# A change to a kernel

A Trainium2 kernel in Tile for eight cores. Each change is traced through the code before it is run; then its result is given, and at the end why.

## The inputs

From the reference program:

~~~python
D_MODEL = 1024
BATCH = 1
SEQ = 512
DEPTH = 2
N_MIXERS = 2
D_FF = ((8 * D_MODEL // 3 + 127) // 128) * 128
HALF_STEP = 0.5
RMS_EPS = 1e-6
MASK_VALUE = -1e30
NSA_HEAD_DIM = 64
NSA_HEADS = D_MODEL // NSA_HEAD_DIM
NSA_KV_HEADS = NSA_HEADS // 4
NSA_GROUP = NSA_HEADS // NSA_KV_HEADS
CMP_BLOCK = 32
CMP_STRIDE = 16
CMP_HIDDEN = NSA_HEAD_DIM
SEL_BLOCK = 64
N_SELECT = 16
WINDOW = 512
Q_BLOCK = 32
FORCED_SCORE = 1e4
NSA_IN = NSA_HEADS * NSA_HEAD_DIM + 6 * NSA_KV_HEADS * NSA_HEAD_DIM + 3 * NSA_HEADS
RWKV_HEAD_DIM = 64
RWKV_HEADS = D_MODEL // RWKV_HEAD_DIM
DECAY_LORA = max(32, int(round(1.8 * D_MODEL ** 0.5 / 32)) * 32)
AAA_LORA = max(32, int(round(1.8 * D_MODEL ** 0.5 / 32)) * 32)
GATE_LORA = max(32, int(round(0.6 * D_MODEL ** 0.8 / 32)) * 32)
GN_EPS = 64e-5
RWKV_IN = 3 * D_MODEL + DECAY_LORA + AAA_LORA + GATE_LORA
kernel_name = 'hybrid_nsa_rwkv7_macaron_sandwich'
_first_inputs = setup_float32
_narrow_inputs = setup_float32
~~~

The reference program's inputs, by name, type and shape, before any split over the cores:

~~~text
x: bfloat16 [1, 512, 1024]
ffn1_norm_pre: bfloat16 [2, 1024]
ffn1_w_gu: bfloat16 [2, 1024, 5632]
ffn1_w_down: bfloat16 [2, 2816, 1024]
ffn1_norm_post: bfloat16 [2, 1024]
mix_norm_pre: bfloat16 [2, 1024]
nsa_w_in: bfloat16 [1, 1024, 2608]
nsa_pe_k: bfloat16 [1, 32, 64]
nsa_w_ck1: bfloat16 [1, 32, 64, 64]
nsa_w_ck2: bfloat16 [1, 64, 64]
nsa_pe_v: bfloat16 [1, 32, 64]
nsa_w_cv1: bfloat16 [1, 32, 64, 64]
nsa_w_cv2: bfloat16 [1, 64, 64]
nsa_w_out: bfloat16 [1, 1024, 1024]
rwkv_mu: bfloat16 [1, 6, 1024]
rwkv_w_in: bfloat16 [1, 1024, 3360]
rwkv_w0: bfloat16 [1, 1024]
rwkv_w_w2: bfloat16 [1, 64, 1024]
rwkv_a0: bfloat16 [1, 1024]
rwkv_w_a2: bfloat16 [1, 64, 1024]
rwkv_w_g2: bfloat16 [1, 160, 1024]
rwkv_k_k: bfloat16 [1, 1024]
rwkv_k_a: bfloat16 [1, 1024]
rwkv_r_k: bfloat16 [1, 16, 64]
rwkv_gn_w: bfloat16 [1, 1024]
rwkv_gn_b: bfloat16 [1, 1024]
rwkv_w_out: bfloat16 [1, 1024, 1024]
mix_norm_post: bfloat16 [2, 1024]
ffn2_norm_pre: bfloat16 [2, 1024]
ffn2_w_gu: bfloat16 [2, 1024, 5632]
ffn2_w_down: bfloat16 [2, 2816, 1024]
ffn2_norm_post: bfloat16 [2, 1024]
~~~

## The kernel

This version passes the check below. Parts that the changes do not touch are left out, as marked.

~~~python
import math
import ml_dtypes
import numpy as np
import concourse.bass as bass
import concourse.tile as tile
from concourse import mybir
ACT = mybir.ActivationFunctionType
ALU = mybir.AluOpType
AX = mybir.AxisListType
BF = mybir.dt.bfloat16
F32 = mybir.dt.float32
NEG = -1e30
S = 512
HT = 256
NCH = S // HT
J = HT // 8
NP = HT // 128
FS = 352
MT = [(0, 128), (128, 128), (256, 96)]
RMS_EPS = 1e-6
GN_EPS = 64e-5
LN2 = math.log(2.0)
# ... lines 23 to 40 left out
LIMIT = [2, 2, 2, 2, 2, 2]
def _bf(a):
    return np.ascontiguousarray(np.asarray(a, np.float32).astype(ml_dtypes.bfloat16))
def _constants():
# ... lines 45 to 58 left out
    blk = (r[:, None] // 16 == r[None, :] // 16).astype(np.float32)
    both = lambda m: np.concatenate([m, m], 0)
    scan = np.ones((128, HT), np.float32)
    scan[:, ::64] = 0.0
# ... lines 63 to 77 left out
    def krows(p, branch):
        rows = np.zeros((9, len(p)), np.float32)
        rows[branch] = 1.0
        for j in range(3):
            rows[3 + 2 * j] = (p // 256) * 256
            rows[4 + 2 * j] = p % 256
        return rows
# ... lines 85 to 97 left out
def kernel(tc: tile.TileContext, ins: dict, outs: list) -> None:
# ... lines 99 to 104 left out
    GR = [list(range(8))]
    pid = nc.partition_id()
    out = outs[0]
    V, A, T = nc.vector, nc.scalar, nc.tensor
    from contextlib import ExitStack
    with ExitStack() as es:
        pool = es.enter_context(tc.sbuf_pool(name="keep", bufs=1))
        work = es.enter_context(tc.sbuf_pool(name="work", bufs=2))
        psum = es.enter_context(tc.psum_pool(name="psum", bufs=1))
        def keep(name, shape, dt=BF):
            return pool.tile(shape, dt, name=name)
        def wk(tag, shape, dt=BF, bufs=2):
            return work.tile(shape, dt, name=tag, tag=tag, bufs=bufs)
        def ps(shape, dt=F32):
            return psum.tile(shape, dt, name="ps", tag="ps", bufs=5)
        warm = psum.tile([128, 512], F32, name="warm", tag="warm", bufs=1)
        def keep_warm(us):
            for _ in range(int(us / 0.131)):
                T.matmul(warm[:, 0:256], ident, first[:, 0:256], start=True, stop=True)
        def px(shape, dt=F32):
            return psum.tile(shape, dt, name="px", tag="px", bufs=2)
        A.preload_act_table_set("natural_log_exp_and_others")
        ld = nc.sync.dma_start
        hold, tasks, clock, srcs, ready_flags, done_states, pool_work, tbase = [None], [], [0.0], {}, set(), [], [], [0.0]
        def add_task(gen, ready, prio, done):
            tasks.append([ready, prio, gen, done])
        wr = keep("wr", [128, 8, 3 * 128 + 288])
        xs = wr[:].rearrange("p k f -> p (k f)")[0:64, 1024:2048]
        RW = 3 * 128 + 288
# ... lines 134 to 140 left out
        GI = {}
# ... lines 142 to 148 left out
        def paced(inst):
            if gates:
                tc.add_manual_dep(inst.ins, gates[-1].name,
                                  mybir.DependencyInfo(mybir.DependencyClass.Sync, mybir.DependencyReason.DATA),
                                  reason="paced load")
        def load_gu(l, w, half):
            if half == 0:
                wgu[l, w] = pool.tile([128, 8, 2 * FS], BF, name=f"wgu{l}{w}", tag=f"wgu{w}", bufs=1)
            src = ins[f"ffn{w}_w_gu"][l]
            paced(ld(out=wgu[l, w][:, :, half * FS:(half + 1) * FS],
                     in_=src[:, bass.ds(pid * FS + half * 2816, FS)].rearrange("(k p) f -> p k f", p=128)))
        def load_dn(l, w):
            wdn[l, w] = pool.tile([128, 3, 1024], BF, name=f"wdn{l}{w}", tag=f"wdn{w}", bufs=1)
            src = ins[f"ffn{w}_w_down"][l]
            paced(ld(out=wdn[l, w][:, 0:2, :], in_=src[0:256, :].rearrange("(m p) d -> p m d", p=128)))
            paced(ld(out=wdn[l, w][0:96, 2, :], in_=src[256:352, :]))
# ... lines 165 to 173 left out
        def con(n):
            o, w = off[n]
            return big[:, o:o + w]
        ident = first[:, 0:128]
        mean1024 = first[:, 128:256]
        NW = 128 + 6 * 64 + 6
        wn = pool.tile([128, 8, NW], BF, name="wn", tag="wn", bufs=1)
# ... lines 181 to 187 left out
        wck = pool.tile([128, 32, 128], BF, name="wck", tag="wck", bufs=1)
# ... lines 189 to 201 left out
        def load_nsa_rest():
            paced(ld(out=wck[0:64, :, 0:64], in_=ins["nsa_w_ck1"][0].rearrange("l d c -> d l c")))
            paced(ld(out=wck[64:128, :, 64:128], in_=ins["nsa_w_cv1"][0].rearrange("l d c -> d l c")))
            paced(ld(out=wc2[0:64, :], in_=ins["nsa_w_ck2"][0]))
            paced(ld(out=wc2[64:128, :], in_=ins["nsa_w_cv2"][0]))
            paced(ld(out=per[:, 0:64], in_=ins["nsa_pe_k"][0]))
            paced(ld(out=per[:, 64:128], in_=ins["nsa_pe_v"][0]))
            paced(ld(out=wno[:], in_=ins["nsa_w_out"][0]))
# ... lines 210 to 214 left out
        RI = {}
# ... lines 216 to 218 left out
        def load_rkv():
            for j in range(3):
                paced(ld(out=wr[:, :, 128 * j:128 * j + 128],
                         in_=rin[:, bass.ds(pid * 128 + 1024 * j, 128)].rearrange("(k p) f -> p k f", p=128)))
        def load_lora():
            paced(ld(out=wr[:, :, 384:672], in_=rin[:, 3072:3360].rearrange("(k p) f -> p k f", p=128)))
            paced(ld(out=mu[:], in_=ins["rwkv_mu"][0]))
            for k in list(RI)[:6]:
                paced(ld(out=rrow[RI[k]:RI[k] + 1, :], in_=ins[k][:, :]))
            paced(ld(out=rrow[6:7, :], in_=ins["rwkv_r_k"][0].rearrange("h n -> (h n)").unsqueeze(0)))
        def load_rest():
            paced(ld(out=wl2[0:64, :], in_=ins["rwkv_w_w2"][0]))
            paced(ld(out=wl2[64:128, :], in_=ins["rwkv_w_a2"][0]))
            paced(ld(out=wg2[:, 0, :], in_=ins["rwkv_w_g2"][0, 0:128, :]))
            paced(ld(out=wg2[0:32, 1, :], in_=ins["rwkv_w_g2"][0, 128:160, :]))
            paced(ld(out=wro[:], in_=ins["rwkv_w_out"][0]))
            add_task(rwkv_prepare(), clock[0] + 20.0, (0, 0), lambda: ready_flags.add("rwkv"))
        def ffn_loads(l, w):
            return [lambda: load_gu(l, w, 0), lambda: load_gu(l, w, 1), lambda: load_dn(l, w)]
        f2, f1b, f2b = ffn_loads(0, 2), ffn_loads(1, 1), ffn_loads(1, 2)
        LOADS = {("norm", 0, 0): [load_nsa_rest], ("norm", 0, 1): f2[0:2], ("ag", 1, 1): [f2[2], load_rkv, load_lora, load_rest],
                 ("norm", 1, 0): f1b[0:2], ("norm", 1, 1): f1b[2:3], ("norm", 2, 1): f2b[0:2], ("norm", 3, 0): f2b[2:3]}
        def loads_at(*key):
            for f in LOADS.get(key, []):
                f()
        agb = [keep(f"agb{c}", [128, 8, 8 * J]) for c in range(NCH)]
        a2d = [keep(f"a2d{c}", [128, 8, 8 * J]) for c in range(NCH)]
        NSEM = 2 * NCH * 6
# ... lines 247 to 249 left out
        def next_sem():
            sem_i[0] += 1
            return cc.sems[sem_i[0] - 1]
        def bc_tok(g):
            return g.unsqueeze(2).to_broadcast([128, 8, J])
        def v3(t):
            return t.rearrange("p (d j) -> p d j", j=J)
# ... lines 257 to 298 left out
        def gain(k, l):
            if k.startswith("ffn") and k.endswith("post"):
                w = 0 if k.startswith("ffn1") else 1
                return ghalf[:, :, 2 * w + l]
            return gt[:, :, GI[k, l]]
        def rstd_of(sq, tag):
            pm = px([128, J])
            for d in range(8):
                T.matmul(pm[:], mean1024, sq[:, J * d:J * d + J], start=d == 0, stop=d == 7)
            ln = wk("ln" + tag, [128, J], F32)
            A.activation(ln[:], pm[:], ACT.Ln, bias=RMS_EPS)
            rs = wk("rs" + tag, [128, J], F32)
            A.activation(rs[:], ln[:], ACT.Exp, scale=-0.5)
            return rs[:].unsqueeze(1).to_broadcast([128, 8, J])
# ... lines 313 to 325 left out
        def a2a_send(c, src):
            sem = next_sem()
            inc = cc.remote_dma_broadcast_einops(a2d[c][:], src[:], remote_sem=sem, rearrange="R p S f -> S p R f")
            cc.wait_inc(sem, inc, acquire=[a2d[c][:]])
# ... lines 330 to 347 left out
        def final_send(c):
            hb = wk(f"hb{c}", [128, HT], BF, bufs=1)
            G = HT // 128
# ... lines 351 to 365 left out
        def uview(c, k, first=False):
            if first:
                return uc[:, k, 1 + HT * c:1 + HT * (c + 1)]
            return agb[c][:, :, J * k:J * k + J]
        evac_i = [0]
        def evac(o, i, scale=None):
            evac_i[0] += 1
            if evac_i[0] % 2:
                if scale is None:
                    A.copy(o, i)
                else:
                    A.mul(o, i, scale)
            else:
                if scale is None:
                    V.tensor_copy(o, i)
                else:
                    V.tensor_scalar(o, i, scale, None, op0=ALU.mult)
# ... lines 383 to 401 left out
        def ffn(l, w, c):
            W, D = wgu[l, w], wdn[l, w]
# ... lines 404 to 423 left out
            while l == 1 and w == 2 and c == 0 and "out4" not in ready_flags:
                yield 0.0, 0.4
            srcs[c] = yield from project_out(c, lambda d: [(D[:sz, m, 128 * d:128 * d + 128], hT[:sz, m, :])
                                                for m, (o, sz) in enumerate(MT)])
            yield 0.6, 1.2
# ... lines 429 to 455 left out
        def nsa(c):
            q = qaug[c]
            lo = c * HT
            def proj(col, dst):
                for k in range(8):
                    last_mm[0] = T.matmul(dst, wn[:, k, col:col + 128], uview(c, k), start=k == 0, stop=k == 7).ins
                    if k % 4 == 3:
                        yield 0.52, 0.0
# ... lines 464 to 478 left out
            evac(kcvc[:, lo:lo + HT], pc[:])
            yield 0.0, 0.0
            V.tensor_copy(uc[:, :, 1 + lo:1 + lo + HT].rearrange("p k (r j) -> p k r j", j=J),
                          agb[c][:].rearrange("p r (k j) -> p k r j", j=J))
            for tt in range(2):
                kb = 2 * c + tt
                pv = ps([128, 134])
                for k in range(8):
                    T.matmul(pv[:], uc[:, k, 1 + lo + 128 * tt:129 + lo + 128 * tt], wn[:, k, 384:518], start=k == 0, stop=k == 7)
                evac(vsel[0][:, kb, 0:64], pv[:, 0:64])
                evac(vsel[1][:, kb, 0:64], pv[:, 64:128])
                ge = wk("ge", [128, 6], F32)
                A.activation(ge[:], pv[:, 128:134], ACT.Exp, scale=-1.0)
                V.tensor_scalar(ge[:], ge[:], 1.0, None, op0=ALU.add)
                V.reciprocal(ngate[:, kb, :], ge[:])
            yield 1.2, 0.0
            while "nsa" not in ready_flags:
                yield 0.0, 0.4
            vcmp = vcmps[c]
            n0, n1 = max(16 * c - 1, 0), 16 * c + 15
            nn = n1 - n0
            ph = ps([128, 16])
            for i in range(32):
                st = 16 * n0 + i
                T.matmul(ph[:, 0:nn], wck[:, i, :], kcvc[:, st:st + 16 * (nn - 1) + 1:16], start=i == 0, stop=i == 31)
            ce = wk("ce", [128, 16], F32)
            A.activation(ce[:, 0:nn], ph[:, 0:nn], ACT.Exp, scale=-1.0, bias=pbias[:, 1:2])
            V.tensor_scalar(ce[:, 0:nn], ce[:, 0:nn], 1.0, None, op0=ALU.add)
            V.reciprocal(ce[:, 0:nn], ce[:, 0:nn])
            V.scalar_tensor_tensor(hid[:, n0:n1], ph[:, 0:nn], pbias[:, 0:1], ce[:, 0:nn], op0=ALU.add, op1=ALU.mult)
            yield 0.9, 1.3
            pkc = ps([64, 16])
            T.matmul(pkc[:, 0:nn], wc2[0:64, :], hid[0:64, n0:n1], start=True, stop=True)
            V.tensor_copy(kaug[0][0:64, n0:n1], pkc[:, 0:nn])
            pvc = ps([32, 64])
            T.matmul(pvc[0:n1, :], hid[64:128, 0:n1], wc2[64:128, :], start=True, stop=True)
            V.tensor_copy(vcmp[0:n1, 0:64], pvc[0:n1, :])
            yield 0.3, 0.4
            nm = wk("nm", [128, 2, 2, 3], BF, bufs=1)
            for qt in range(2):
                nk = (2 * c + qt + 1) * 128
                for h in range(2):
                    yield 0.15 if qt + h else 0.0, 0.0
                    lhs = q[0:73, h, 128 * qt:128 * qt + 128]
                    p0 = ps([128, 32])
                    T.matmul(p0[:, 0:n1], lhs, kaug[0][:, 0:n1], start=True, stop=False)
                    T.matmul(p0[:, 0:n1], ident, con("mc")[:, 32 * (2 * c + qt):32 * (2 * c + qt) + n1],
                             start=False, stop=True)
                    V.tensor_reduce(nm[:, qt, h, 0:1], p0[:, 0:n1], AX.X, ALU.max, negate=True)
                    for b in (1, 2):
                        p1 = ps([128, S])
                        T.matmul(p1[:, 0:nk], lhs, kaug[b][:, 0:nk], start=True, stop=False)
                        T.matmul(p1[:, nk - 128:nk], ident, con("tri_qk"), start=False, stop=True)
                        V.tensor_reduce(nm[:, qt, h, b:b + 1], p1[:, 0:nk], AX.X, ALU.max, negate=True)
                        yield 0.2, nk / 960 - 0.1
            yield 0.2, 0.9
            pn = ps([3, 2, HT], BF)
            for qt in range(2):
                for h in range(2):
                    T.transpose(pn[:, h, 128 * qt:128 * qt + 128], nm[:, qt, h, :], ident)
            V.tensor_copy(q[64:67, :, :], pn[:])
            yield 0.3, 0.5
            pc0 = ps([32, 2, HT])
            T.matmul(pc0[0:n1], kaug[0][:, 0:n1], q[:], start=True, stop=False)
            T.matmul(pc0[0:n1], ident[0:32, 0:n1],
                     con("mct")[0:32, lo:lo + HT].unsqueeze(1).to_broadcast([32, 2, HT]), start=False, stop=True)
            pcb = wk("pcb", [32, 2, HT], BF, bufs=1)
            A.activation(pcb[0:n1], pc0[0:n1], ACT.Exp)
            prob = {}
            for kb in range(2 * c + 2):
                q0 = 128 if kb == 2 * c + 1 else 0
                for b in (1, 2):
                    p2 = ps([128, 2, HT])
                    diag = kb >= 2 * c
                    T.matmul(p2[:, :, q0:HT], kaug[b][:, 128 * kb:128 * kb + 128], q[:, :, q0:HT],
                             start=True, stop=not diag)
                    if diag:
                        d0 = 128 * (kb - 2 * c)
                        T.matmul(p2[:, :, d0:d0 + 128], ident,
                                 con("tri_kq").unsqueeze(1).to_broadcast([128, 2, 128]), start=False, stop=True)
                    pr = wk(f"pr{kb}{b}", [128, 2, HT], BF, bufs=1)
                    A.activation(pr[:, :, q0:HT], p2[:, :, q0:HT], ACT.Exp)
                    yield 0.5 if q0 == 0 else 0.35, 0.0
                    prob[kb, b] = pr
            yield 0.2, 0.9
            oT = wk("oT", [128, HT])
            o1s = []
            for qt in range(2):
                qg = 2 * c + qt
                po = ps([128, 2, 3, 65])
                for h in range(2):
                    T.matmul(po[:, h, 0, :], pcb[0:n1, h, 128 * qt:128 * qt + 128], vcmp[0:n1, :], start=True, stop=True)
                    for b in (1, 2):
                        for kb in range(qg + 1):
                            T.matmul(po[:, h, b, :], prob[kb, b][:, h, 128 * qt:128 * qt + 128],
                                     vsel[b - 1][:, kb, :], start=kb == 0, stop=kb == qg)
                sc = wk("sc", [128, 2, 3], F32)
                V.reciprocal(sc[:], po[:, :, :, 64])
                V.tensor_tensor(sc[:], sc[:], ngate[:, qg, :].rearrange("p (h b) -> p h b", b=3), op=ALU.mult)
                if qg == 0:
                    V.tensor_tensor(sc[:, :, 0], sc[:, :, 0], validf[:], op=ALU.mult)
                og = wk("og", [128, 2, 3, 64], BF, bufs=1)
                V.tensor_tensor(og[:], po[:, :, :, 0:64], sc[:].unsqueeze(3).to_broadcast([128, 2, 3, 64]), op=ALU.mult)
                o1 = wk("o1", [128, 2, 64], BF)
                V.tensor_tensor(o1[:], og[:, :, 0, :], og[:, :, 1, :], op=ALU.add)
                V.tensor_tensor(o1[:], o1[:], og[:, :, 2, :], op=ALU.add)
                o1s.append(o1)
                yield 0.35 * (qg + 1), 0.0
            yield 0.0, 1.7
            for qt in range(2):
                pt2 = ps([128, 128], BF)
                T.transpose(pt2[:], o1s[qt][:].rearrange("p h d -> p (h d)"), ident)
                evac(oT[:, 128 * qt:128 * qt + 128], pt2[:])
            yield 0.2, 0.4
            srcs[c] = yield from project_out(c, lambda d: [(wno[:, 128 * d:128 * d + 128], oT[:])])
            yield 0.6, 0.9
        rv = keep("rv", [128, 10], F32)
        Sst = {}
        def rwkv_prepare():
            yield 0.0, 0.0
            pg2 = px([128, 8, 18], BF)
            nc.gpsimd.memset(uc[:, :, 0:1], 0.0)
            for d in range(8):
                T.transpose(pg2[:, d, 0:6], mu[:, 128 * d:128 * d + 128], ident[0:6, 0:6])
            V.tensor_copy(gt[:, :, 12:18], pg2[:, :, 0:6])
            cols = [(0, 128, 0), (128, 128, 1), (256, 128, 2), (384, 64, 3), (448, 64, 4), (512, 160, 5)]
            mub = keep("mub", [128, 8, 6])
            V.tensor_copy(mub[:], pg2[:, :, 0:6])
            def fold(o, w, j, k):
                nc.gpsimd.tensor_tensor(wr2[:, k:k + 2, o:o + w], wr[:, k:k + 2, o:o + w],
                                        mub[:, k:k + 2, j:j + 1].to_broadcast([128, 2, w]), op=ALU.mult)
            def rest(k):
                nc.gpsimd.tensor_tensor(wr[:, k, :], wr[:, k, :], wr2[:, k, :], op=ALU.subtract)
            for k in range(0, 8, 2):
                pool_work.extend([lambda o=o, w=w, j=j, k=k: fold(o, w, j, k) for o, w, j in cols])
                pool_work.extend([lambda k=k: rest(k), lambda k=k: rest(k + 1)])
            pr = px([128, 7], BF)
            T.transpose(pr[:], rrow[:], ident[0:7, 0:7])
            V.tensor_copy(rv[:, 0:7], pr[:])
            V.tensor_scalar(rv[:, 7:8], rv[:, 0:1], -1.0, None, op0=ALU.mult)
            V.tensor_scalar(rv[:, 8:9], rv[:, 1:2], -1.0, None, op0=ALU.mult)
            V.tensor_scalar(rv[:, 9:10], rv[:, 3:4], -1.0, 1.0, op0=ALU.mult, op1=ALU.add)
            s32 = wk("s32", [128, 64], F32)
            sb = wk("sb", [128, 64], BF, bufs=6)
            nc.gpsimd.memset(s32[:], 0.0)
            nc.gpsimd.memset(sb[:], 0.0)
            Sst[0] = (s32, sb)
        def rwkv(c):
            lo = c * HT
            col = lambda k: rv[:, RI[k]:RI[k] + 1]
            V.tensor_copy(uc[:, :, 1 + lo:1 + lo + HT].rearrange("p k (r j) -> p k r j", j=J),
                          agb[c][:].rearrange("p r (k j) -> p k r j", j=J))
            yield 0.0, 0.56
            def proj(o, w, dst):
                for k in range(8):
                    T.matmul(dst, wr[:, k, o:o + w], uc[:, k, 1 + lo:1 + lo + HT], start=k == 0, stop=False)
                    T.matmul(dst, wr2[:, k, o:o + w], uc[:, k, lo:lo + HT], start=False, stop=k == 7)
                    yield 0.27, 0.0
            def f32(n, bufs=2):
                return wk("rw_" + n, [128, HT], F32, bufs=bufs)
            def b16(n, bufs=2):
                return wk("rw_" + n, [128, HT], BF, bufs=bufs)
            def sigmoid(dst, src, e, l, scale=1.0, bias=None, mul=1.0, rows=slice(0, 128)):
                if bias is None:
                    A.activation(e[rows], src, ACT.Exp, scale=-scale)
                else:
                    A.activation(e[rows], src, ACT.Exp, scale=-scale, bias=bias)
                V.tensor_scalar(e[rows], e[rows], 1e18, None, op0=ALU.min)
                A.activation(l[rows], e[rows], ACT.Ln, bias=1.0)
                A.activation(dst, l[rows], ACT.Exp, scale=-1.0, bias=math.log(mul))
            pwa = ps([128, HT])
            yield from proj(384, 128, pwa[:])
            e0, l0 = f32("e", 2), f32("l", 2)
            th = b16("th")
            sigmoid(th[0:64], pwa[0:64, :], e0, l0, scale=2.0, mul=2.0, rows=slice(0, 64))
            V.tensor_scalar(th[0:64], th[0:64], -1.0, None, op0=ALU.add)
            V.tensor_copy(th[64:128], pwa[64:128, :])
            pkk = ps([128, HT])
            yield from proj(128, 128, pkk[:])
            k32 = wk(f"pr2{c + 1}", [128, HT], F32, bufs=1)
            A.copy(k32[:], pkk[:])
            ksq = b16("ksq")
            A.activation(ksq[:], pkk[:], ACT.Square, scale=col("rwkv_k_k"))
            yield 0.0, 0.0
            pw = ps([128, HT])
            T.matmul(pw[:], wl2[0:64, :], th[0:64], start=True, stop=True)
            pa = ps([128, HT])
            T.matmul(pa[:], wl2[64:128, :], th[64:128], start=True, stop=True)
            pss = ps([128, HT])
            T.matmul(pss[:], con("bones"), ksq[:], start=True, stop=True)
            e1, l1, e2, l2 = f32("e", 2), f32("l", 2), f32("e", 2), f32("l", 2)
            A.activation(e1[:], pw[:], ACT.Exp, scale=-1.0, bias=rv[:, 7:8])
            A.activation(e2[:], pa[:], ACT.Exp, scale=-1.0, bias=rv[:, 8:9])
            ssm = f32("ssm", 1)
            V.tensor_scalar(e1[:], e1[:], 1e18, None, op0=ALU.min)
            V.tensor_scalar(ssm[:], pss[:], 1e-24, None, op0=ALU.max)
            made = {}
            def elementwise():
                V.tensor_scalar(e2[:], e2[:], 1e18, None, op0=ALU.min)
                A.activation(l1[:], e1[:], ACT.Ln, bias=1.0)
                lw = f32("lw")
                A.activation(lw[:], l1[:], ACT.Exp, scale=-1.0, bias=-0.5)
                A.activation(l2[:], e2[:], ACT.Ln, bias=1.0)
                cum = f32("cum", 1)
                V.tensor_tensor_scan(cum[:], con("scan"), lw[:], 0.0, op0=ALU.mult, op1=ALU.add)
                yield 0.0, 1.0
                a32 = f32("a32")
                A.activation(a32[:], l2[:], ACT.Exp, scale=-1.0)
                A.activation(ssm[:], ssm[:], ACT.Ln, scale=float(2 ** 20))
                rn = f32("rn")
                A.activation(rn[:], ssm[:], ACT.Exp, scale=-0.5, bias=10 * LN2)
                km = f32("km", 1)
                V.tensor_scalar(km[:], a32[:], col("rwkv_k_a"), rv[:, 9:10], op0=ALU.mult, op1=ALU.add)
                yield 0.0, 0.8
                pm = f32("pm", 1)
                V.tensor_tensor(pm[:], cum[:], lw[:], op=ALU.subtract)
                A.activation(pm[:], pm[:], ACT.Exp, scale=-1.0)
                Pi = f32("Pi", 1)
                A.activation(Pi[:], cum[:], ACT.Exp)
                kk = f32("kk", 1)
                V.scalar_tensor_tensor(kk[:], k32[:], col("rwkv_k_k"), rn[:], op0=ALU.mult, op1=ALU.mult)
                yield 0.0, 0.6
                ka = f32("e", 2)
                V.tensor_tensor(ka[:], kk[:], a32[:], op=ALU.mult)
                aT = b16("aT")
                V.tensor_tensor(aT[:], kk[:], pm[:], op=ALU.mult)
                yield 0.0, 0.6
                P = wk(f"pr0{c + 1}", [128, HT], F32, bufs=1)
                A.activation(P[:], cum[:], ACT.Exp, scale=-1.0)
                bT = b16("bT")
                V.tensor_tensor(bT[:], ka[:], Pi[:], op=ALU.mult)
                made.update(aT=aT, bT=bT, P=P)
                yield 0.0, 0.3
                V.tensor_tensor(km[:], km[:], k32[:], op=ALU.mult)
                kT = b16("kT")
                V.tensor_tensor(kT[:], km[:], Pi[:], op=ALU.mult)
                made["kT"] = kT
                yield 0.0, 0.6
                while "r32" not in made:
                    yield 0.0, 0.3
                rT = b16("rT")
                V.tensor_tensor(rT[:], made["r32"][:], P[:], op=ALU.mult)
                rkk = b16("rkk")
                V.scalar_tensor_tensor(rkk[:], made["r32"][:], col("rwkv_r_k"), km[:], op0=ALU.mult, op1=ALU.mult)
                made["rT"] = rT
                made["rkk"] = rkk
                yield 0.0, 0.5
                made["all"] = True
            yield 0.6, 0.0
            add_task(elementwise(), clock[0] + 0.5, (4, c, -1), lambda: None)
            gate_out = []
            def gate_branch():
                pg1 = ps([128, HT])
                yield from proj(512, 128, pg1[:])
                pg2 = ps([32, HT])
                yield from proj(640, 32, pg2[:])
                gh = wk("rw_gh", [128, 2, HT], BF, bufs=2)
                e3, l3 = f32("e", 2), f32("l", 2)
                sigmoid(gh[:, 0, :], pg1[:], e3, l3)
                e4, l4 = f32("e", 2), f32("l", 2)
                sigmoid(gh[0:32, 1, :], pg2[:], e4, l4, rows=slice(0, 32))
                yield 0.0, 1.6
                pgg = ps([128, HT])
                T.matmul(pgg[:], wg2[:, 0, :], gh[:, 0, :], start=True, stop=False)
                T.matmul(pgg[:], wg2[0:32, 1, :], gh[0:32, 1, :], start=False, stop=True)
                gg = b16("gg")
                A.copy(gg[:], pgg[:])
                yield 0.3, 0.4
                gate_out.append(gg)
            add_task(gate_branch(), 0.0, (4, 2, c), lambda: None)
            prr = ps([128, HT])
            yield from proj(0, 128, prr[:])
            r32 = wk(f"pr3{c + 1}", [128, HT], F32, bufs=1)
            A.copy(r32[:], prr[:])
            made["r32"] = r32
            pv = ps([128, HT])
            yield from proj(256, 128, pv[:])
            vT = b16("vT")
            V.tensor_copy(vT[:], pv[:])
            yield 0.0, 0.0
            while "bT" not in made:
                yield 0.0, 0.3
            aT, bT, P = made["aT"], made["bT"], made["P"]
            yield 0.0, 0.3
            combos = [(pr, p, h) for pr in range(NP) for p in range(2) for h in range(2)]
            hs = lambda h: slice(64 * h, 64 * h + 64)
            def chan(x, pr, p, h):
                return x[hs(h), 128 * pr + 64 * p:128 * pr + 64 * p + 64]
            def outer(x, y):
                banks = [ps([128, NP, 64]) for _ in range(2)]
                for pr, p, h in combos:
                    T.matmul(banks[h][hs(p), pr, :], chan(x, pr, p, h), chan(y, pr, p, h), start=True, stop=True)
                return banks
            mat_store = (pool.tile([128, 4096], BF, name="rw_mat0", tag="wn", bufs=1) if c == 0 else
                         pool.tile([128, 4096], BF, name="rw_mat1", tag="wck", bufs=1))
            mat_at = [0]
            def matrix(n):
                i = mat_at[0]
                mat_at[0] += 1
                if i >= 16:
                    return wk("rw_" + n, [128, NP, 2, 64])[:]
                return mat_store[:, 256 * i:256 * i + 256].rearrange("p (a b c) -> p a b c", a=NP, b=2)
            def mb(n):
                return con(n).unsqueeze(1).to_broadcast([128, 2 * NP, 64])
            def m4(t):
                return t.rearrange("p a b c -> p (a b) c")
            def masked(banks, n, mask):
                o = matrix(n)
                for h in range(2):
                    V.tensor_tensor(o[:, :, h, :], banks[h][:], con(mask).unsqueeze(1).to_broadcast([128, NP, 64]), op=ALU.mult)
                return o
            def by_parity():
                return [ps([128, NP, 64]) for _ in range(2)]
            def pview(t):
                return t[:].rearrange("q (r p t) -> q r p t", r=NP, p=2)
            def prod(x, y, width=64):
                pmat = ps([128, NP, 2, width])
                for pr, p, h in combos:
                    T.matmul(pmat[hs(p), pr, h, :], x[hs(p), pr, h, :], y[hs(p), pr, h, :], start=True, stop=True)
                return pmat
            def mat(n, pmat, eng):
                o = matrix(n)
                if eng == "a":
                    A.copy(m4(o), m4(pmat[:]))
                else:
                    V.tensor_copy(m4(o), m4(pmat[:]))
                return o
            def plus(n, pmat, z):
                o = matrix(n)
                V.tensor_tensor(m4(o), m4(pmat[:]), m4(z), op=ALU.add)
                return o
            pT = outer(aT, bT)
            pTT = outer(bT, aT)
            Td = masked(pT, "Td", "m_td")
            TdT = masked(pTT, "TdT", "m_tdt")
            To = masked(pT, "To", "m_to")
            Z1 = matrix("Z1")
            V.tensor_tensor(m4(Z1), mb("eye64"), m4(TdT), op=ALU.subtract)
            yield 0.4, 1.1
            T2 = mat("T2", prod(TdT, Td), "a")
            T2T = mat("T2T", prod(Td, TdT), "v")
            while "kT" not in made:
                yield 0.0, 0.3
            kT = made["kT"]
            MTm = masked(outer(kT, aT), "MT", "m_su")
            yield 0.8, 0.7
            Z2 = plus("Z2", prod(T2, Z1), Z1)
            T4 = mat("T4", prod(T2T, T2), "a")
            T4T = mat("T4T", prod(T2, T2T), "v")
            while "all" not in made:
                yield 0.0, 0.3
            rT, rkk = made["rT"], made["rkk"]
            BTm = masked(outer(bT, rT), "BT", "m_iu")
            yield 0.8, 0.7
            T8 = mat("T8", prod(T4T, T4), "a")
            Z3 = plus("Z3", prod(T4, Z2), Z2)
            ptk = ps([128, NP, 4, 128], BF)
            for pr in range(NP):
                for j, x in enumerate((aT, bT, kT, vT)):
                    T.transpose(ptk[:, pr, j, :], x[:, 128 * pr:128 * pr + 128], ident)
            tok = wk("rw_tok", [128, NP, 4, 128])
            A.copy(tok[:, :, 2:4], ptk[:, :, 2:4])
            A.copy(tok[:, :, 0:2], ptk[:, :, 0:2])
            yield 0.9, 0.5
            Z4 = plus("Z4", prod(T8, Z3), Z3)
            KTm = masked(outer(kT, rT), "KT", "m_iu")
            yield 0.4, 0.6
            E = mat("E", prod(Z4, To), "a")
            ET = mat("ET", prod(To, Z4), "v")
            R = wk("rw_Ra", [128, NP, 2, 128])
            pmv = ps([128, NP, 2, 64])
            for pr, p, h in combos:
                T.matmul(pmv[hs(p), pr, h, :], MTm[hs(p), pr, h, :], tok[hs(p), pr, 3, hs(h)], start=True, stop=True)
            for pr in range(NP):
                V.tensor_copy(R[:, pr, :, 0:64], tok[:, pr, 0, :].rearrange("p (h d) -> p h d", h=2))
            A.copy(R[:, :, :, 64:128].rearrange("p a b c -> p (a b) c"), m4(pmv[:]))
            yield 1.0, 0.7
            pbn = ps([128, HT])
            T.matmul(pbn[:], con("bones"), rkk[:], start=True, stop=True)
            bon = wk(f"pr1{c + 1}", [128, HT], F32, bufs=1)
            E2T = mat("E2T", prod(E, ET), "v")
            V.tensor_tensor(bon[:], pbn[:], vT[:], op=ALU.mult)
            R1 = wk("rw_Rb", [128, NP, 2, 128])
            A.copy(m4(R1[:]), m4(prod(Z4, R, 128)[:]))
            yield 1.0, 0.7
            R2 = wk("rw_Ra", [128, NP, 2, 128])
            V.tensor_tensor(m4(R2[:]), m4(prod(E2T, R1, 128)[:]), m4(R1[:]), op=ALU.add)
            yield 0.5, 0.63
            Rn = wk("rw_Rb", [128, NP, 2, 128])
            V.tensor_tensor(m4(Rn[:]), m4(prod(ET, R2, 128)[:]), m4(R2[:]), op=ALU.subtract)
            yield 0.5, 0.63
            prp = by_parity()
            for pr, p, h in combos:
                T.matmul(prp[p][hs(h), pr, :], Rn[hs(p), pr, h, 0:64], BTm[hs(p), pr, h, :], start=True, stop=True)
            rp = b16("rp")
            for p in range(2):
                V.tensor_tensor(pview(rp)[:, :, p, :], prp[p][:], pview(rT)[:, :, p, :], op=ALU.add)
            pnt = by_parity()
            for pr, p, h in combos:
                T.matmul(pnt[p][hs(h), pr, :], Rn[hs(p), pr, h, 0:64], tok[hs(p), pr, 1, hs(h)], start=True, stop=True)
            G = b16("G")
            for p in range(2):
                A.copy(pview(G)[:, :, p, :], pnt[p][:])
            phh = by_parity()
            for pr, p, h in combos:
                T.matmul(phh[p][hs(h), pr, :], tok[hs(p), pr, 2, hs(h)], tok[hs(p), pr, 3, hs(h)], start=True, stop=False)
                T.matmul(phh[p][hs(h), pr, :], tok[hs(p), pr, 1, hs(h)], Rn[hs(p), pr, h, 64:128], start=False, stop=True)
            HP = f32("HP")
            for n in range(2 * NP):
                pl = P[:, 64 * n + 63:64 * n + 64]
                if n % 2 == 0:
                    V.tensor_scalar(HP[:, 64 * n:64 * n + 64], phh[n % 2][:, n // 2, :], pl, None, op0=ALU.mult)
                else:
                    A.mul(HP[:, 64 * n:64 * n + 64], phh[n % 2][:, n // 2, :], pl)
            py = by_parity()
            for pr, p, h in combos:
                T.matmul(py[p][hs(h), pr, :], tok[hs(p), pr, 3, hs(h)], KTm[hs(p), pr, h, :], start=True, stop=False)
                T.matmul(py[p][hs(h), pr, :], Rn[hs(p), pr, h, 64:128], BTm[hs(p), pr, h, :], start=False, stop=True)
            y0 = f32("a32")
            for p in range(2):
                A.copy(pview(y0)[:, :, p, :], py[p][:])
            yield 1.6, 0.84
            while len(done_states) < c:
                yield 0.0, 0.7
            s32, sb = Sst[0]
            states = []
            for n in range(2 * NP):
                pl = P[:, 64 * n + 63:64 * n + 64]
                states.append(sb)
                x = wk("rw_x", [128, 64], F32)
                V.scalar_tensor_tensor(x[:], s32[:], pl, HP[:, 64 * n:64 * n + 64], op0=ALU.mult, op1=ALU.add)
                pst = ps([128, 64])
                for h in range(2):
                    T.matmul(pst[hs(h), :], G[hs(h), 64 * n:64 * n + 64], sb[hs(h), :], start=True, stop=True)
                nb = wk("sb", [128, 64], BF, bufs=6)
                V.scalar_tensor_tensor(nb[:], pst[:], pl, x[:], op0=ALU.mult, op1=ALU.add)
                ns = wk("s32", [128, 64], F32)
                V.scalar_tensor_tensor(ns[:], pst[:], pl, x[:], op0=ALU.mult, op1=ALU.add)
                s32, sb = ns, nb
                yield 0.2, 0.7
            Sst[0] = (s32, sb)
            done_states.append(c)
            py2 = ps([128, HT])
            for pr, p, h in combos:
                T.matmul(chan(py2, pr, p, h), states[2 * pr + p][hs(h), :], chan(rp, pr, p, h), start=True, stop=True)
            yb = b16("yb")
            V.tensor_tensor(yb[:], py2[:], y0[:], op=ALU.add)
            yield 0.3, 0.7
            pmn = ps([128, HT])
            T.matmul(pmn[:], con("cent"), yb[:], start=True, stop=True)
            ysq = b16("ysq")
            A.activation(ysq[:], pmn[:], ACT.Square)
            yc = b16("yc")
            V.tensor_copy(yc[:], pmn[:])
            yield 0.15, 0.7
            pvr = ps([128, HT])
            T.matmul(pvr[:], con("bmean"), ysq[:], start=True, stop=True)
            lv = f32("lv", 1)
            A.activation(lv[:], pvr[:], ACT.Ln, bias=GN_EPS)
            A.activation(lv[:], lv[:], ACT.Exp, scale=-0.5)
            while not gate_out:
                yield 0.0, 0.3
            gg = gate_out[0]
            V.scalar_tensor_tensor(bon[:], bon[:], col("rwkv_gn_b"), gg[:], op0=ALU.add, op1=ALU.mult)
            wy = f32("km", 1)
            V.scalar_tensor_tensor(wy[:], yc[:], col("rwkv_gn_w"), gg[:], op0=ALU.mult, op1=ALU.mult)
            V.tensor_tensor(wy[:], wy[:], lv[:], op=ALU.mult)
            z = b16("z")
            V.tensor_tensor(z[:], wy[:], bon[:], op=ALU.add)
            yield 0.15, 1.7
            if c == 1:
                ready_flags.add("out4")
            srcs[c] = yield from project_out(c, lambda d: [(wro[:, 128 * d:128 * d + 128], z[:])])
            yield 1.2, 1.26
        steps = []
        for l in range(2):
            steps.append((lambda c, l=l: ffn(l, 1, c), ("ffn1_norm_post", l), ("mix_norm_pre", l)))
            steps.append((nsa if l == 0 else rwkv, ("mix_norm_post", l), ("ffn2_norm_pre", l)))
            steps.append((lambda c, l=l: ffn(l, 2, c), ("ffn2_norm_post", l),
                          ("ffn1_norm_pre", 1) if l == 0 else None))
        def compute(n, c):
            if n == 0:
                yield from first_norm(2 * c)
                yield from first_norm(2 * c + 1)
            if n == 1 and c == 0:
                add_task(nsa_prepare(), clock[0], (0, 1), lambda: None)
            if n == 4:
                while "rwkv" not in ready_flags:
                    yield 0.0, 0.5
                pool_turn(len(pool_work))
            yield from steps[n][0](c)
        def norms(n, c):
            _, gp, gn = steps[n]
            while (n, c) == (5, 0) and (4, 1) not in ready_flags:
                yield 0.0, 0.5
            yield from reduce_and_norm(n, c, gain(*gp))
            if gn is None:
                yield from final_send(c)
            else:
                yield from prenorm_send(c, gain(*gn))
        def pool_turn(count):
            for _ in range(min(count, len(pool_work))):
                pool_work.pop(0)()
        def after_norm(n, c):
            ready_flags.add((n, c))
            pool_turn(8 if (n, c) == (1, 0) else 4)
            if n < 5:
                waiting[n + 1].append((c, tbase[0] + 2.3))
                admit(n + 1)
        def after_compute(n, c):
            a2a_send(c, srcs.pop(c))
            pool_turn(5)
            if n == 0 and c == 0:
                own_x()
                clock[0] += 1.2
            add_task(norms(n, c), tbase[0] + 2.3 + (1.2 if n == 0 and c == 0 else 0.0), (-1, n, c), lambda: after_norm(n, c))
            running[n] -= 1
            admit(n)
        def admit(n):
            while waiting[n] and running[n] < LIMIT[n]:
                c, ready = waiting[n].pop(0)
                running[n] += 1
                add_task(compute(n, c), ready, (n, c, 0), lambda c=c: after_compute(n, c))
        waiting = [[] for _ in range(6)]
        running = [0] * 6
        with tc.manual_schedule(engines={mybir.EngineType.PE, mybir.EngineType.Pool}):
            waiting[0] = [(c, 6.0 * c) for c in range(NCH)]
            admit(0)
            while tasks:
                now = [x for x in tasks if x[0] <= clock[0]]
                if not now:
                    ready = min(x[0] for x in tasks)
                    keep_warm(1.0 * (ready - clock[0]))
                    clock[0] = ready
                    continue
                if hold[0] is not None:
                    now = [x for x in now if x is hold[0] or x[1][0] < 0]
                x = min(now, key=lambda x: x[1])
                try:
                    if x[1][0] < 0:
                        with tc.high_priority(offset=200):
                            w, lat, *held = next(x[2])
                    else:
                        w, lat, *held = next(x[2])
                    clock[0] += w
                    x[0] = clock[0] + lat
                    if held or hold[0] is x:
                        hold[0] = x if held else None
# ... lines 1027 to 1032 left out
~~~

## The check

Each version is built for the chip and then run in the instruction-level simulator with its race detector on. The run must end, and the outputs must be finite and agree with the reference within bounds. A version can fail by a data race, a semaphore race, a deadlock, NaN or inf, wrong values, a read of memory that it has not written, or a refusal by the build. The simulator fills memory that was never written with NaN and refuses most reads of bytes that still belong to an earlier tile. Tile gives a tile its slot at its first write; tiles of one tag take their slots in the order in which the code first writes them, while other ready work may be reordered; a deadlock over slots is found when the kernel is built. The race detector takes semaphore waits and drains, with what follows from them, as order. Queue order serves between TensorE's matmuls and transposes, except in the row-tile case below; on another engine it does not order a compute instruction's write after an earlier compute instruction's read, whatever the distance. It also counts as data races, when nothing orders them, two engines on one PSUM bank and 32-partition quadrant, reads included; two matmuls from different row tiles of one tiling mode into one bank and quadrant; and two Pool instructions in which different Q7 cores both read or both write the same 16 partitions, the cores being counted from each operand's start partition. A wait on an engine's compute instruction covers its earlier compute instructions. Most reads of SBUF or PSUM bytes last written under another tensor's name are refused, padding included.

## Change 1, to the kernel above

~~~diff
--- before.py
+++ after.py
@@ -745,7 +745,7 @@
                 A.copy(gg[:], pgg[:])
                 yield 0.3, 0.4
                 gate_out.append(gg)
-            add_task(gate_branch(), 0.0, (4, 2, c), lambda: None)
+            add_task(gate_branch(), clock[0] + 15.0 * (1 - c), (4, c, 1), lambda: None)
             prr = ps([128, HT])
             yield from proj(0, 128, prr[:])
             r32 = wk(f"pr3{c + 1}", [128, HT], F32, bufs=1)
~~~

### Trace

1. One hunk. It alters the arguments of `add_task(gate_branch(), ...)`. Ready time goes from `0.0` to `clock[0] + 15.0 * (1 - c)`, and priority from `(4, 2, c)` to `(4, c, 1)`. The body is the same. Moved in emission order are its tiles: `ps` (5 bufs), `rw_e` and `rw_l` (2 each), `rw_gh`, `rw_gg`, and its PE reads of `wr`, `wr2`, `uc`. No shape, index or semaphore call changes.

2. Emission loop. `x = min(now, key=lambda x: x[1])` takes the smallest ready key. For chunk 0 the order is elementwise `(4,0,-1)`, main `(4,0,0)`, gate `(4,0,1)`, and only then chunk 1: `(4,1,-1)`, `(4,1,0)`, `(4,1,1)`. Formerly both gates ranked below both mains. Now gate 0, once ready, outranks every chunk 1 task.

3. Can the emission hang at `while not gate_out: yield 0.0, 0.3`? The poll sets main 0 ready 0.3 later, so it leaves `now`. If nothing else is ready, `clock[0] = ready` advances time to the gate. The gate itself polls no flag. Closed.

4. Are the gate's inputs intact when it runs late? It reads `uc[:, k, lo:...]`, `wr`, `wr2`, `wg2`. `mat_store` takes tags `wn` and `wck`, not those tiles. The printed `uc` writer for chunk 1 writes columns from 257 up, while gate 0 reads columns 0 to 256. `gg` is read only after `gate_out.append(gg)`. Closed.

5. PSUM slots. Gate 0 holds `pg1` across 8 yields, then `pg1` and `pg2` until the sigmoids: two of five. Chunk 1 main can be frozen with one open tile (`pwa`, `pkk`, `prr` or `pv`), making three. Main 0 may then call `by_parity()`, two banks written alternately: five. The next pair waits for evacuations on ACT or DVE, which do not need the held tiles.

6. Could gate 1 also hold two, making six? Gate 1 ranks after main 1, whose `proj` yields `0.27, 0.0` and stays ready, so gate 1 begins only after main 1 has emitted `vT`. Main 1 needs 32 projection steps, 8.6 us, fitted into chunk 0's gaps. Step 8 estimates about 21 by the time gate 0 is ready, so the two gates should not be open together.

7. The `rw_e`/`rw_l` order. Main 1 emits `e1'`, `e2'`, then `yield 0.6, 0.0`; only afterwards is elementwise added, ready 0.5 later, to emit `l1'` and `l2'`. If gate 0's sigmoids fall between, the tags run `e1', e2', e3, e4` and `l3, l4, l1', l2'`. Then `e3` needs `e1'` or `e2'` released, those releases need the Ln writes of `l1'` or `l2'`, and these come after `l3`, which reads `e3`. That is a cycle. Formerly main 1 stayed ready through the window and kept the lowest-ranked gate out.

8. Does gate 0 enter that window? With main 0 at t=0: 0.56 + 2.16 + 2.16 + 0.6 puts `add_task` near 5.5, so the gate is ready near 20.5. Main 0 finishes `pv` near 9.8 and `outer` is emitted near 10.3. If chunk 1 is ready by 9.8, the gaps give it 2, 5, 3, 3, 2 steps up to 16.75. The sixteenth projection step lands near 17.4, and `e1'`, `e2'` are emitted at once, with clock 18.0 after. Main 0 takes 1.0; elementwise is then added near 19.0 and runs near 19.55. The window closes about 1 us before gate 0 is ready. A later chunk 1 would shift it into the window.

9. The chunk offset rests on `ffn`, `reduce_and_norm` and `prenorm_send`, partly left out. One ffn chunk has about 48 + 24 matmuls of 256 columns, near 8 us, consistent with chunk 1 ready by 9.8. The cycle is not established on this estimate, but the margin is narrow.

10. After the window: with `l1', l2'` emitted first, `l3` waits on `lw` and `l4` on `a32`, both in elementwise, with no dependence on gate 0. `ka'` follows `e3, e4`, released by `l3, l4`. Within each chunk, its own main and elementwise outrank its gate. No cycle.

11. Forecast: ordering inserted by Tile covers the moved accesses, and no new operand appears. The riskiest point is gate 0's `e3`/`l3` against main 1's `e1'`/`l1'`. What keeps them apart is `clock[0] + 15.0 * (1 - c)`, together with elementwise 1 running first, by about 1 us. A pass is the likelier result; a slot deadlock is the failure if the estimate slips.

Verdict before the run: it passes the check (chance of passing: 62 in 100).

### Result

The version deadlocked.

~~~text
concourse.bass_interp.DeadlockException: Deadlock detected!
Tile rw_e_2813 (needed by I-2815, InstActivation from kernel.py::643) is waiting for a slot of tag 'rw_e' (without tag= or offset=, a tile's tag is its name) of pool 'work' (bufs=2); all of that tag's slots are held by rw_e_2630, rw_e_2632.
If the tiles on a line above must be live at the same time, raise bufs= for their tag or give some of them another tag.
Core 0, ins I-2816, InstTensorScalarPtr from kernel.py::646 deadlocked waiting for instruction I-2815, InstActivation from kernel.py::643 to complete in instruction I-2816
Core 0, ins I-2817, InstActivation from kernel.py::647 deadlocked waiting for instruction I-2816, InstTensorScalarPtr from kernel.py::646 to complete in instruction I-2817
Core 0, ins I-2818, InstActivation from kernel.py::648 deadlocked waiting for instruction I-2817, InstActivation from kernel.py::647 to complete in instruction I-2818
Core 0, ins I-2821, InstActivation from kernel.py::643 deadlocked waiting for instruction I-2815, InstActivation from kernel.py::643 to start in instruction I-2821
Core 0, ins I-2822, InstTensorScalarPtr from kernel.py::646 deadlocked waiting for instruction I-2821, InstActivation from kernel.py::643 to complete in instruction I-2822
Core 0, ins I-2823, InstActivation from kernel.py::647 deadlocked waiting for instruction I-2822, InstTensorScalarPtr from kernel.py::646 to complete in instruction I-2823
Core 0, ins I-2823, InstActivation from kernel.py::647 deadlocked waiting for instruction I-2817, InstActivation from kernel.py::647 to start in instruction I-2823
Core 0, ins I-2824, InstActivation from kernel.py::648 deadlocked waiting for instruction I-2823, InstActivation from kernel.py::647 to complete in instruction I-2824
Core 0, ins I-2826, InstActivation from kernels/tile_o
~~~

## Trying a fix

Step 7 found this cycle. `rw_e_2630` and `rw_e_2632` fit chunk 1's `e1`, `e2`; `rw_e_2813`, written at line 643 by I-2815, is gate 0's `e3`. Step 8's margin was wrong: resuming main 1 ranks below gate 0. Both Ln writes must accompany `e1`, `e2`.

~~~diff
--- before.py
+++ after.py
@@ -673,11 +673,11 @@
             V.tensor_scalar(e1[:], e1[:], 1e18, None, op0=ALU.min)
             V.tensor_scalar(ssm[:], pss[:], 1e-24, None, op0=ALU.max)
+            V.tensor_scalar(e2[:], e2[:], 1e18, None, op0=ALU.min)
+            A.activation(l1[:], e1[:], ACT.Ln, bias=1.0)
+            A.activation(l2[:], e2[:], ACT.Ln, bias=1.0)
             made = {}
             def elementwise():
-                V.tensor_scalar(e2[:], e2[:], 1e18, None, op0=ALU.min)
-                A.activation(l1[:], e1[:], ACT.Ln, bias=1.0)
                 lw = f32("lw")
                 A.activation(lw[:], l1[:], ACT.Exp, scale=-1.0, bias=-0.5)
-                A.activation(l2[:], e2[:], ACT.Ln, bias=1.0)
                 cum = f32("cum", 1)
                 V.tensor_tensor_scan(cum[:], con("scan"), lw[:], 0.0, op0=ALU.mult, op1=ALU.add)
~~~

With no yield between `e1`, `e2` and their Ln readers, both tags are written in matching order, whatever the clock. `l3` and `l4` then wait only for the `lw` and `a32` Exps, which need neither gate 0 nor PE. No space is added. The remaining risk is tag `rw_km` with one slot: `wy` of chunk 0 may wait for chunk 1's `rkk`, which needs `prr` emitted before chunk 0's projection out; that order is estimated to hold by about 2 us. Chance of passing: 77 in 100.

The patched version passed the check.

The run confirms that writing `l1`, `l2` beside `e1`, `e2` removes the deadlock; the `rw_km` order, estimated partly over left-out lines, was not tested separately, nor was the patched version run on a chip. The patch cures the fault and keeps the change whole; three instructions lose their later place. "must accompany" is too strong: separate tags for the gate would break this cycle too, if there is room for them. Main 1's rank is not what decides: by the recount below, main 1 resumes before gate 0 is ready, and what gate 0 then keeps out is elementwise 1. "nor PE" is too broad as well: `y0`, copied from `py`, shares the two slots of `rw_a32` and may have to be first written before chunk 1's `a32`.

## Why change 1 failed

The rule is Tile's: tiles of one tag are first written in code order, and a slot is taken at the first write. With two slots each, `rw_e` and `rw_l` have to be entered in matching order by main and gate. Before the change, `(4, 2, c)` ranked the gate below both mains, and main 1 stayed ready from `e1`, `e2` until elementwise 1 could run.

On a chip. The build stops while the instructions are being ordered, so no program exists and nothing reaches a chip.

The trace in hindsight. Steps 8 and 11 set aside the cycle that step 7 had derived. Step 8 concluded: "The window closes about 1 us before gate 0 is ready." That assumed chunk 1 was ready by 9.8, and its count was wrong on that assumption too. Main 0 stays ready through its projections, so main 1 takes its first turn at 9.8, and that turn ends in `yield 0.0, 0.56`. Main 0 resumes at 10.1, so the first gap holds no projection step, not 2.

Recounted with the printed yields, `e1'`, `e2'` come near 18.7 and elementwise 1 is ready near 19.8, while main 0's next turn carries the clock from about 19.6 to 20.6. Gate 0, ready near 20.5, is then taken first. By then main 1 has taken 17 projection steps, not the about 21 of step 6, whose conclusion stands. These times still rest on 9.8, which depends on left-out lines. Step 9 called the margin narrow, yet step 11 took the pass as likelier.

Step 2 had noted that gate 0 outranks every chunk 1 task, elementwise 1 included. Once ready inside the window, gate 0 keeps chunk 1 out: its two `proj` calls make 16 yields of `0.27, 0.0`, about 4.3 us, with no latency, and its sigmoids follow. No flag orders `l1`, `l2` before `l3`, so only a clock value stood between them. The patched version needs no such margin, because no yield separates the first writes of the two tags.

To carry over. When a task's priority or ready time changes and it shares two slot tags with another task, look for a yield between that other task's first writes of the two tags. If only an estimated clock margin keeps the moved task out of that gap, count the resulting slot cycle as the likely outcome.
